# A change to a kernel

A Trainium2 kernel in raw Bass. Each change is traced through the code before it is run; then its result is given, and at the end why.

## The inputs

From the reference program:

~~~python
D_MODEL = 1024
BATCH = 1
SEQ = 1024
DEPTH = 1
MEM_LEN = 256
RW_HEADS = 8
RW_HEAD_DIM = 64
RW_WIDTH = RW_HEADS * RW_HEAD_DIM
DECAY_LORA = 64
AAA_LORA = 64
GATE_LORA = 128
RW_COLS = 3 * RW_WIDTH + DECAY_LORA + AAA_LORA + GATE_LORA
GN_EPS = 64e-5
ML_HEADS = 4
ML_HEAD_DIM = 128
ML_WIDTH = ML_HEADS * ML_HEAD_DIM
ML_CONV = 4
ML_CHUNK = 64
ML_COLS = 4 * ML_WIDTH + 2 * ML_HEADS
ML_NORM_EPS = 1e-6
IN_COLS = RW_COLS + ML_COLS + 2 * D_MODEL
D_FF = 2816
FFN_HALF = 0.5
XA_HEADS = 4
XA_HEAD_DIM = D_MODEL // XA_HEADS
NORM_EPS = 1e-5
kernel_name = "hybrid_rwkv7_mlstm_macaron_memxattn"
~~~

The reference program's inputs, by name, type and shape:

~~~text
x: float32 [1, 1024, 1024]
mem: float32 [1, 256, 1024]
ffn1_norm: float32 [1, 1024]
ffn1_w_gate: float32 [1, 1024, 2816]
ffn1_w_up: float32 [1, 1024, 2816]
ffn1_w_down: float32 [1, 2816, 1024]
mix_norm: float32 [1, 1024]
w_in: float32 [1, 1024, 5896]
rw_mu: float32 [1, 1792]
rw_w0: float32 [1, 512]
rw_w2: float32 [1, 64, 512]
rw_a0: float32 [1, 512]
rw_a2: float32 [1, 64, 512]
rw_g2: float32 [1, 128, 512]
rw_k_k: float32 [1, 512]
rw_k_a: float32 [1, 512]
rw_r_k: float32 [1, 8, 64]
rw_gn_w: float32 [1, 512]
rw_gn_b: float32 [1, 512]
ml_conv_w: float32 [1, 4, 1024]
ml_conv_b: float32 [1, 1024]
ml_i_b: float32 [1, 4]
ml_f_b: float32 [1, 4]
ml_norm: float32 [1, 512]
w_up_rw: float32 [1, 512, 1024]
w_up_ml: float32 [1, 512, 1024]
w_out: float32 [1, 1024, 1024]
xa_norm: float32 [1, 1024]
mem_norm: float32 [1, 1024]
xa_wq: float32 [1, 1024, 1024]
xa_wkv: float32 [1, 1024, 2048]
xa_wo: float32 [1, 1024, 1024]
ffn2_norm: float32 [1, 1024]
ffn2_w_gate: float32 [1, 1024, 2816]
ffn2_w_up: float32 [1, 1024, 2816]
ffn2_w_down: float32 [1, 2816, 1024]
final_norm: float32 [1024]
~~~

## The kernel

This version passes the check below. Parts that the changes do not touch are left out, as marked.

~~~python
from contextlib import ExitStack, nullcontext
import numpy as np
import concourse.bass as bass
from concourse import mybir
P = 128
D = 1024
T = 1024
KD = D // P
HALF = 512
NHALF = T // HALF
MEM = 256
FF = 2816
FFC = FF // P
FF_PARTS = (8, 8, 6)
SEG = 128
NSEG = T // SEG
NH = 8
HD = 64
RC = 4
# ... lines 20 to 23 left out
LEVELS = 7
DEC = SEG + 1
# ... lines 26 to 37 left out
C_ID, C_ONES, C_HONES, C_LOW, C_UP, C_UPEQ, C_LEV = (n * P for n in range(7))
C_ADD = C_LEV + LEVELS * P
# ... lines 40 to 57 left out
        self.next = 0
        assert len(self.where) == self.n
    def sig(self, name):
        assert self.names[self.next % self.n] == name, (name, self.names[self.next % self.n])
        self.next += 1
        return self.sem, 1
    def at(self, name, it):
        return self.sem, (it + 1) * self.n + self.where[name]
# ... lines 66 to 79 stand in the diff
B_DVE = ["dS", "S", "yc", "ve", "g1", "g2", "g3", "y1"]
B_POOL = ["bvb", "ysq", "y2", "y3", "y4"]
M_PE = ["kT", "vT", "S", "num", "dC", "yT"]
M_ACT = ["E", "nm", "ktok", "vtok", "D", "aden", "lnv", "rsv"]
M_DVE = ["P", "qe", "dmax", "rec", "hm", "st", "mv", "ve", "C", "g1", "g2", "g3", "yn", "y1"]
M_POOL = ["arg", "kw", "zg", "dec"]
XP_PE, XP_ACT, XP_DVE = ["S"], ["q", "e"], ["mx", "nmx", "r", "p"]
XO_PE, XO_ACT, XO_DVE = ["T", "O"], ["pt", "hi"], ["lo"]
ROWS_SEQ, ROWS_ACT, FINAL_SEQ = 11, 2, 53
def layer_kernel(nc, a, out):
# ... lines 90 to 106 left out
    def place(group, after, name, shape, dt=F32):
        at = top.get(group, top[after] if after else base)
# ... lines 109 to 132 left out
    def inside(first, byte, name, shape, dt=F32):
        at = top[first] + byte
# ... lines 135 to 151 left out
    dec, cum, Pp, Pi = (place("mix", "small", n, [P, RC, DEC]) for n in ("dec", "cum", "Pp", "Pi"))
    hend, pend = (place("mix", "small", n, [P, RC, 1]) for n in ("hend", "pend"))
# ... lines 154 to 156 left out
    kk, ksq, rkb, ssc, rinv, nw, ga, kmod, alpha, beta, kap, rho, gout, bv, atok, btok, ktok, vtok, W1m = (
        mix(n) for n in ("kk", "ksq", "rkb", "ssc", "rinv", "nw", "ga", "kmod", "alpha", "beta", "kap", "rho", "gout",
                         "bv", "atok", "btok", "ktok", "vtok", "W1m"))
    gu, kka = rkb, nw
    Am, Bm, Mv, Mu, Uf = (mix(n, (P, NH, SEG)) for n in ("Am", "Bm", "Mv", "Mu", "Uf"))
    Ar, Ur, Tr, Wr, Qr = (mix(n, (P, NH, SEG), F32R) for n in ("Ar", "Ur", "Tr", "Wr", "Qr"))
    AL = mix("AL", (P, 2, NH, SEG), F32R)
    Zm, Un = mix("Zm", (P, NH, HD)), mix("Un", (P, NH, HD))
    St, S0s = mix("St", (P, RC, HD)), mix("S0s", (P, RC, HD))
# ... lines 166 to 200 left out
    G = [nc.alloc_psum_tensor(f"G{n}", [P, NHALF, HALF], F32) for n in range(4)]
    def flat(ap):
        return ap.rearrange("p a b -> p (a b)")
    def con(col, n=P, rows=P):
        return cst[0:rows, col:col + n]
    def v1(name, k=0):
        return vec[:, VCOL[name] + k:VCOL[name] + k + 1]
    def vbc(name, width):
        return vec[:, VCOL[name]:VCOL[name] + RC].unsqueeze(2).to_broadcast([P, RC, width])
# ... lines 210 to 254 left out
    f_pe, f_act, f_dve, f_pool = (Steps(sem(n), x) for n, x in (
        ("f_pe", F_PE), ("f_act", F_ACT), ("f_dve", F_DVE), ("f_pool", F_POOL)))
    b_pe, b_act, b_dve, b_pool = (Steps(sem(n), x) for n, x in (
        ("b_pe", B_PE), ("b_act", B_ACT), ("b_dve", B_DVE), ("b_pool", B_POOL)))
    m_pe, m_act, m_dve, m_pool = (Steps(sem(n), x) for n, x in (
        ("m_pe", M_PE), ("m_act", M_ACT), ("m_dve", M_DVE), ("m_pool", M_POOL)))
# ... lines 261 to 264 left out
    ACT_STEPS = (nsq_act, nh_act, mh_act, sp_act, mg_act, l_act, f_act, b_act, m_act, xp_act, xo_act)
    DVE_STEPS = (nsq_dve, nh_dve, mh_dve, rp_dve, cv_dve, sp_dve, mg_dve, f_dve, b_dve, m_dve, xp_dve, xo_dve)
    PE_STEPS = (l_pe, f_pe, b_pe, m_pe, xp_pe, xo_pe)
    POOL_STEPS = (l_pool, f_pool, b_pool, m_pool)
    MIX_FREE, MIX_READY, MIX_DONE = 1, 2, 3
    stream = []
    for f in (1, 2):
# ... lines 272 to 275 left out
        first = 0
        for part, c_ in enumerate(FF_PARTS):
            stream.append(([f"wg{f}", f"wu{f}"], c_, 8, first))
            stream.append(([f"wd{f}_{part}"], KD, c_, 0))
            first += c_
    def runs():
        u = 0
        for names, n, tiles, first in stream:
            yield names, n, tiles, first, u
# ... lines 285 to 318 left out
    def bank_act(n):
        return G[n % 2]
    def bank_dve(n):
        return G[2 + n % 2]
    @block.sync
    def _(sp):
        def segment(ap, i):
# ... lines 326 to 332 stand in the diff
                sp.dma_start(ab[:], rows_d[0:2, :, cols].unsqueeze(0).to_broadcast([P, 2, MH, SEG])).then_inc(rows_in, 16)
                sp.dma_start(tk[:], rows_d[2:4, :, cols].rearrange("k h t -> t k h"),
                             allow_slow_non_contiguous=True).then_inc(rows_in, 16)
            if back:
                sp.wait_ge(*m_dve.at("y1", i - 1))
                sp.dma_start(segment(y_d[RC:KD], i - 1), myo[:]).then_inc(ym_out, 16)
            if front:
                sp.dma_start(zm[:], segment(zml_d, i)).then_inc(zm_in, 16)
        def mixers_io():
            sp.wait_ge(phase_end, 3 * MIX_FREE)
            for k, row in enumerate((arow, erow, grow, mrow)):
                sp.dma_start(rows_d[k], row[:]).then_inc(rows_out, 16)
            sp.wait_ge(rows_out, 4 * 16)
            pipelined(sp, iteration)
            sp.wait_ge(phase_end, 3 * MIX_DONE)
        for names, n, tiles, first, u0 in runs():
            w, m = tiles * P, len(names)
            def load(k, name, idx, u):
                sp.wait_ge(split_made, u + (credit - 1))
                sp.dma_start(raw[:, k, 0:w], a[name][idx]).then_inc(raw_in[k], 16)
# ... lines 353 to 355 left out
            with loop(sp, n // rounds) as i:
                for r in range(rounds):
                    for j, name in enumerate(names):
                        o = r * m + j
                        load((u0 + o) % 2, name, i * rounds + (r + first), i * (rounds * m) + (u0 + o))
    @block.gpsimd
    def _(pool):
# ... lines 363 to 366 left out
        tt = nc.gpsimd.tensor_tensor
        def copies(col, n=NH):
            return con(col).unsqueeze(1).to_broadcast([P, n, P])
# ... lines 370 to 374 left out
        def iteration(i, front, back, more=True):
            F, B, M = f_pool, b_pool, m_pool
            j = i - 1
            def output():
                pool.wait_ge(*b_dve.at("y1", j))
                tt(Ys[:], Ys[:], vbc("rw_gn_w", SEG), ALU.mult).then_inc(*B.sig("y2"))
                pool.wait_ge(*B.at("y2", j))
                tt(Ys[:], Ys[:], bvb[:], ALU.add).then_inc(*B.sig("y3"))
                pool.wait_ge(*B.at("y3", j))
                pool.wait_ge(yr_out, i * 16)
                tt(yo[:], Ys[:], gout[:], ALU.mult).then_inc(*B.sig("y4"))
            if back:
                tt(bvb[:], bv[:], vbc("rw_gn_b", SEG), ALU.add).then_inc(*B.sig("bvb"))
            if front:
                pool.wait_ge(rows_in, i * 32 + 32)
                tt(ab[:, 0], ab[:, 0], copies(C_ADD, MH), ALU.add).then_inc(*M.sig("arg"))
                pool.wait_ge(*f_dve.at("kmod", i))
# ... lines 392 to 394 left out
                pool.wait_ge(*f_act.at("Pi", i))
                tt(kap[:], kmod[:], Pi[:, :, 1:DEC], ALU.mult).then_inc(*F.sig("kap"))
                pool.wait_ge(*b_pe.at("Y", j))
                tt(rho[:], zs[:, 0:4, :], Pp[:, :, 1:DEC], ALU.mult).then_inc(*F.sig("rho"))
            if back:
                pool.wait_ge(*b_dve.at("yc", j))
                tt(ysq[:], Ys[:], Ys[:], ALU.mult).then_inc(*B.sig("ysq"))
# ... lines 402 to 405 left out
            tt(kw[:], mktok[:], Db[:, :, SEG - 1:SEG].to_broadcast([P, MH, SEG]), ALU.mult).then_inc(*M.sig("kw"))
            pool.wait_ge(zm_in, i * 16 + 16)
            tt(zm[:, 12:16, :], zm[:, 12:16, :], vbc("ml_norm", SEG), ALU.mult).then_inc(*M.sig("zg"))
            for n in range(1, MASKED + 1):
                for e, x in enumerate(SETS):
                    if n == 1:
                        pool.wait_ge(*f_dve.at(f"A{x}", i))
                    else:
                        pool.wait_ge(*f_pe.at(f"A0{x}" if n == 2 else f"W{n - 2}{x}", i))
# ... lines 415 to 418 left out
            tt(CN[:], CN[:], Eb[:, :, SEG - 1:SEG].to_broadcast([P, MH, SEG + 1]), ALU.mult).then_inc(*M.sig("dec"))
            if back:
# ... lines 421 to 425 left out
        for names, n, tiles, first, u0 in runs():
            w, total = tiles * P, n * len(names)
            def split(k, u, turn):
                pool.wait_ge(unit_used, u + (credit - 1))
                pool.wait_ge(raw_in[k], turn * 16)
                nc.gpsimd.tensor_tensor(whi[:, k, 0:w], raw[:, k, 0:w], zero[:].to_broadcast([P, w]),
# ... lines 432 to 444 left out
    def _(pe):
# ... lines 446 to 454 left out
        def product(bank, k, tiles, hi, lo, chunk_ready=None):
# ... lines 456 to 473 left out
        def pairs(n, first, body):
            if first:
# ... lines 476 to 481 left out
        def gemm(n, by, tiles=8, hi=hhi, lo=hlo, chunk_ready=None, after_first=None):
            count = c.act if by == "act" else c.dve
            def body(i, first):
                for r in range(min(n, 2)):
# ... lines 486 to 488 left out
                    product(bank, (c.unit + r) % 2, range(tiles), hi, lo,
                            chunk_ready if first and r == 0 else None).then_inc(unit_used, 1)
                    if first and r == 0 and after_first:
# ... lines 492 to 508 left out
        def ffn(nt):
            for part, n in enumerate(FF_PARTS):
                def body(i, first):
                    for r in range(2):
                        act_bank(i * 2 + (c.act + r))
                        unit_ready(i * 4 + (c.unit + 2 * r))
                        product(bank_act(c.act + r), (c.unit + 2 * r) % 2, range(KD), hhi, hlo,
                                norm_chunk if first and r == 0 else None).then_inc(unit_used, 1)
                        if first and r == 0:
# ... lines 518 to 528 left out
        def ahead(i):
            pe.wait_ge(*f_dve.at("Q", i - 1))
            pe.wait_ge(*l_act.at("ad", i))
            for r in range(RC):
                nc.tensor.matmul(G[1][:, 0, r * P:(r + 1) * P], loraw[0:HD, 0, r * P:(r + 1) * P], lora[0:HD, :],
                                 start=True, stop=True)
                last = nc.tensor.matmul(G[1][:, 1, r * P:(r + 1) * P], loraw[HD:P, 0, r * P:(r + 1) * P],
                                        lora[HD:P, :], start=True, stop=True)
            last.then_inc(*l_pe.sig("lora"))
        def iteration(i, front, back, more=True):
            F, B, M = f_pe, b_pe, m_pe
            j = i - 1
            g0, g1, g2, m0, m1 = G[0], G[1], G[2], G[3][:, 0, :], G[3][:, 1, :]
            heads = [(e * RC + r, e, r, slice(e * HD, (e + 1) * HD)) for r in range(RC) for e in range(2)]
# ... lines 543 to 546 left out
            def gram(left, right, dst):
                for n, e, r, rows in heads:
                    last = nc.tensor.matmul(dst[:, e, r * P:(r + 1) * P], left[rows, r, :], right[rows, r, :],
                                            start=True, stop=True)
                return last
# ... lines 552 to 556 left out
            def pair(h):
                return G[3][:, h // 2, h % 2 * (SEG + 1):(h % 2 + 1) * (SEG + 1)]
            def stay_awake(bank, n):
                for _ in range(n):
                    nc.tensor.matmul(bank, idr[:, 0:P], idr[:], start=True, stop=True)
            if front:
                stay_awake(g0[:, 1, :], 6)
                pe.wait_ge(*f_act.at("Zc", i - 1))
                pe.wait_ge(*l_pool.at("sq", i))
                nc.tensor.matmul(g0[:, 0, :], con(C_HONES), flat(ksq[:]), start=True, stop=True).then_inc(*F.sig("ss"))
# ... lines 567 to 595 stand in the diff
                last.then_inc(*B.sig("dS"))
            if front:
                pe.wait_ge(*l_act.at("ta", i))
                pe.wait_ge(*f_pool.at("rkb", i))
                nc.tensor.matmul(g0[:, 1, :], con(C_HONES), flat(rkb[:]), start=True,
                                 stop=True).then_inc(*F.sig("bonus"))
# ... lines 602 to 607 stand in the diff
                pe.wait_ge(*b_dve.at("dS", j))
                pe.wait_ge(*f_dve.at("Q", i - 1))
                turn(g1[:, 1, :], zs[:, 8:12, :]).then_inc(*F.sig("vT"))
                pe.wait_ge(*f_dve.at("bv", i))
                turn(g0[:, 1, :], beta).then_inc(*F.sig("bT"))
                pe.wait_ge(*f_pool.at("kap", i))
                turn(g1[:, 0, :], kap).then_inc(*F.sig("kT"))
            if back:
                pe.wait_ge(*b_act.at("Y1", j))
                nc.tensor.matmul(g2[:, 0, :], con(C_HONES), flat(Ys[:]), start=True, stop=True).then_inc(*B.sig("mean"))
# ... lines 618 to 625 stand in the diff
            if not front:
                return
            pe.wait_ge(*m_act.at("ktok", i))
            for h in range(MH):
                last = nc.tensor.matmul(m0[:, h * SEG:(h + 1) * SEG], zm[:, MH + h, :], zm[:, h, :], start=True, stop=True)
            last.then_inc(*M.sig("S"))
            def four(dst, e, left, right):
                for n in range(e * RC, (e + 1) * RC):
                    last = nc.tensor.matmul(dst[:, e, n % RC * P:(n % RC + 1) * P], left[:, n, :], right(n),
                                            start=True, stop=True)
                return last
            stay_awake(g2[:, 0, :], 3)
            for e, x in enumerate(SETS):
# ... lines 639 to 648 stand in the diff
                    pe.wait_ge(*m_dve.at("qe", i))
                    for h in range(MH):
                        nc.tensor.matmul(pair(h), Pb[:, h, :], mvx[:, h, :], start=True, stop=False)
                        last = nc.tensor.matmul(pair(h), qe[:, h, :], CN[:, h, :], start=False, stop=True)
                    last.then_inc(*M.sig("num"))
                elif n == 3:
                    pe.wait_ge(*m_pool.at("kw", i))
                    pe.wait_ge(*m_dve.at("hm", i))
                    for h in range(MH):
                        last = nc.tensor.matmul(pair(h), kw[:, h, :], mvx[:, h, :], start=True, stop=True)
                    last.then_inc(*M.sig("dC"))
                elif n == 4:
# ... lines 661 to 668 stand in the diff
                    if n <= MASKED:
                        pe.wait_ge(*f_pool.at(f"am{n}{x}", i))
                    elif n == MASKED + 1:
# ... lines 672 to 681 stand in the diff
                mlstm(n)
                pe.wait_ge(*f_act.at(f"Tc{n}b", i))
                four(g0, 1, Tr, lambda n: Wr[:, n, :]).then_inc(*F.sig(f"E{n}b"))
            for x in SETS:
                pe.wait_ge(*f_dve.at(f"U{LEVELS - 1}{x}", i))
            eight(g1, Am, Ur[:].bitcast(F32)).then_inc(*F.sig("F"))
# ... lines 688 to 694 stand in the diff
            if more:
                ahead(i + 1)
            pe.wait_ge(*f_dve.at("Uf", i))
            for n, e, r, rows in heads:
                last = nc.tensor.matmul(g2[rows, 1, r * P:(r + 1) * P], atok[:, r, rows], Uf[:, n, :],
                                        start=True, stop=True)
            last.then_inc(*F.sig("Wst"))
            for n, e, r, rows in heads:
                last = nc.tensor.matmul(g0[:, 0, n * HD:(n + 1) * HD], Bm[:, n, :], vtok[:, r, rows],
                                        start=True, stop=True)
            last.then_inc(*F.sig("Z"))
            for r in range(RC):
                last = nc.tensor.matmul(g2[:, 0, r * P:(r + 1) * P], loraw[:, 1, r * P:(r + 1) * P], gsig[:],
                                        start=True, stop=True)
            last.then_inc(*F.sig("gate"))
        def merge():
            def output_chunk(t):
                pe.wait_ge(*sp_dve.at(f"l{t % 2}", t // 2))
            def body(i, first):
                for r in range(2):
                    for n in range(2):
# ... lines 716 to 722 left out
                        last = product(bank, (c.unit + r) % 2, range(n * RC, (n + 1) * RC),
                                       yhi[:, n * RC:(n + 1) * RC, :], ylo[:, n * RC:(n + 1) * RC, :],
                                       output_chunk if first and r == 0 else None)
# ... lines 726 to 728 left out
        def keys_values():
            for part in range(2):
                with pe.Fori(0, KD // 2) as i:
                    for r in range(2):
# ... lines 733 to 739 left out
                        else:
                            for m in range(2):
                                rows, dst = slice(m * P, (m + 1) * P), bank[:, m, 0:P]
                                for t in range(KD):
                                    wh, wl = whi[:, k, t * P:(t + 1) * P], wlo[:, k, t * P:(t + 1) * P]
                                    nc.tensor.matmul(dst, memhi[:, t, rows], wh, start=t == 0, stop=False)
                                    nc.tensor.matmul(dst, memhi[:, t, rows], wl, start=False, stop=False)
                                    last = nc.tensor.matmul(dst, memlo[:, t, rows], wh, start=False, stop=t == KD - 1)
                        last.then_inc(unit_used, 1)
                c.advance(unit=KD, act=KD)
        def attend(i, front, back):
            g0, g1, g2, g3 = G
            j = i - 1
            if back:
# ... lines 754 to 759 left out
            if front:
                pe.wait_ge(*xp_act.at("e", i - 1))
                pe.wait_ge(*xp_act.at("q", i))
                for h in range(XH):
                    for n in range(2):
                        last = nc.tensor.matmul(flat(g0[:])[:, h * MEM:(h + 1) * MEM], qs[:, 2 * h + n, :],
                                                kTx[:, 2 * h + n, :], start=n == 0, stop=n == 1)
                last.then_inc(*xp_pe.sig("S"))
            if back:
                pe.wait_ge(*xo_act.at("pt", j))
                pe.wait_ge(*xo_dve.at("lo", j - 1))
                for n in range(KD):
                    for m in range(2):
                        last = nc.tensor.matmul(flat(g2[:])[:, n * P:(n + 1) * P], vx[:, m, n * P:(n + 1) * P],
# ... lines 774 to 802 left out
    def _(act):
# ... lines 804 to 814 left out
        def split_chunks(gain, hi, ready, park=False):
            for k in range(KD):
# ... lines 817 to 820 left out
                if gain:
                    activation(hi[:, k, :], x_, ACT.Copy, scale=v1(gain, k)).then_inc(*nh_act.sig(f"c{k % 2}"))
# ... lines 823 to 831 left out
        def norm_root(ms, r):
# ... lines 833 to 837 left out
            activation(r, r, ACT.Exp, scale=-0.5).then_inc(norm_r, 1)
            c.advance(norms=1, dve=1)
        def mem_norm():
# ... lines 841 to 845 left out
            for k in range(KD):
                act.wait_ge(*mh_dve.at(f"h{k % 2}", k // 2))
                activation(memhi[:, k, :], memh[:, k % 2, :], ACT.Copy).then_inc(*mh_act.sig(f"c{k % 2}"))
        def ffn(gain, hi, nms, park=False):
            norm_root(nms, nrx[:])
            for n in FF_PARTS:
                with loop(act, n // 2) as i:
                    for r in range(2):
# ... lines 854 to 856 left out
                        activation(ahi[:, i * 2 + r, :], s1[:], ACT.Copy).then_inc(a_hi, 1)
# ... lines 858 to 909 left out
        def ahead_gate(i):
            activation(gsig[:], zs[:, 13, :], ACT.Tanh, scale=0.5).then_inc(*l_act.sig("gt"))
        def ahead(i, gate=True):
            act.wait_ge(zs_in, i * 16 + 16)
            activation(lora[0:HD, :], zs[0:HD, 12, :], ACT.Tanh).then_inc(*l_act.sig("th"))
            activation(lora[HD:P, :], zs[HD:P, 12, :], ACT.Copy).then_inc(*l_act.sig("ad"))
            act.wait_ge(*l_pe.at("lora", i))
            for r in range(RC):
                last = activation(dec[:, r, 1:DEC], G[1][:, 0, r * P:(r + 1) * P], ACT.Tanh, scale=0.5,
                                  bias=hw0[:, r:r + 1])
            last.then_inc(*l_act.sig("tw"))
            for r in range(RC):
                last = activation(ga[:, r, :], G[1][:, 1, r * P:(r + 1) * P], ACT.Tanh, scale=0.5,
                                  bias=hw0[:, RC + r:RC + r + 1])
            last.then_inc(*l_act.sig("ta"))
            if gate:
                ahead_gate(i)
        def iteration(i, front, back, more=True):
            F, B, M = f_act, b_act, m_act
            j = i - 1
            g0, g1, g2, m0, m1 = G[0], G[1], G[2], G[3][:, 0, :], G[3][:, 1, :]
            if front:
                log_exp_tables()
                act.wait_ge(rows_in, i * 32 + 32)
                act.wait_ge(*m_dve.at("C", i - 1))
                activation(Eb[:], ab[:, 1], ACT.Exp).then_inc(*M.sig("E"))
                activation(nmt[:], tk[:, 1, :], ACT.Exp, scale=-1.0).then_inc(*M.sig("nm"))
                act.wait_ge(*f_dve.at("cc", i))
                activation(flat(Pp[:]), flat(dec[:]), ACT.Exp, scale=-KAPPA).then_inc(*F.sig("P"))
                activation(flat(Pi[:]), flat(dec[:]), ACT.Exp, scale=KAPPA).then_inc(*F.sig("Pi"))
                act.wait_ge(*f_dve.at("ssc", i))
                activation(flat(rinv[:]), flat(ssc[:]), ACT.Ln, scale=2.0 ** 20).then_inc(*F.sig("lnn"))
                act.wait_ge(*F.at("lnn", i))
                activation(flat(rinv[:]), flat(rinv[:]), ACT.Exp, scale=-0.5,
# ... lines 944 to 951 stand in the diff
                    rows = slice(e * HD, (e + 1) * HD)
                    activation(flat(Ys[rows]), g2[rows, e, :], ACT.Copy).then_inc(*B.sig(f"Y{e}"))
            if front:
                for name, dst, src in (("a", atok, g0[:, 0, :]), ("v", vtok, g1[:, 1, :]), ("b", btok, g0[:, 1, :]),
                                       ("k", ktok, g1[:, 0, :])):
                    act.wait_ge(*f_pe.at(f"{name}T", i))
                    if name == "v":
                        act.wait_ge(*b_pe.at("dS", j))
                    activation(flat(dst[:]), src, ACT.Copy).then_inc(*F.sig(f"{name}tok"))
                act.wait_ge(*m_pe.at("kT", i))
                activation(flat(mktok[:]), m0, ACT.Copy).then_inc(*M.sig("ktok"))
                act.wait_ge(*m_pe.at("vT", i))
                activation(mvx[:, :, 0:SEG], m1.rearrange("p (h v) -> p h v", h=MH), ACT.Copy).then_inc(*M.sig("vtok"))
# ... lines 965 to 968 left out
            def output_root():
                act.wait_ge(*b_dve.at("ve", j))
                activation(flat(yrs[:]), flat(yve[:]), ACT.Ln).then_inc(*B.sig("lnv"))
                act.wait_ge(*B.at("lnv", j))
                activation(flat(yrs[:]), flat(yrs[:]), ACT.Exp, scale=-0.5).then_inc(*B.sig("rsv"))
# ... lines 974 to 979 left out
            for e, x in enumerate(SETS):
                act.wait_ge(*f_dve.at(f"A{x}", i))
                activation(half(Ar, e), half(Am, e), ACT.Copy).then_inc(*F.sig(f"Ar{x}"))
            if back:
                output_root()
            for n in range(1, LEVELS):
                for e, x in enumerate(SETS):
                    act.wait_ge(*f_pe.at(f"W{n}{x}", i))
                    activation(half(Wr, e), g1[:, e, :], ACT.Copy).then_inc(*F.sig(f"Wc{n}{x}"))
                    act.wait_ge(*f_pe.at(f"V{n}{x}", i))
                    activation(half(Tr, e), g2[:, e, :], ACT.Copy).then_inc(*F.sig(f"Tc{n}{x}"))
                if n == 1:
                    act.wait_ge(*m_pe.at("num", i))
                    activation(aden[:].rearrange("p (b h) -> p b h", b=2), pairs_of(G[3])[:, :, :, SEG], ACT.Abs).then_inc(
                        *M.sig("aden"))
                if n == 3:
                    act.wait_ge(*m_dve.at("ve", i))
                    activation(mrs[:], mve[:], ACT.Ln).then_inc(*M.sig("lnv"))
                    act.wait_ge(*M.at("lnv", i))
                    activation(mrs[:], mrs[:], ACT.Exp, scale=-0.5).then_inc(*M.sig("rsv"))
            act.wait_ge(*f_pe.at("V", i))
            activation(flat(Tr[:]), flat(g2[:]), ACT.Copy).then_inc(*F.sig("Tc"))
            if more:
                nc.scalar.preload_act_table(ACT.Tanh)
            if more:
                ahead(i + 1, gate=False)
            act.wait_ge(*f_pe.at("Wst", i))
            activation(flat(W1m[:]), g2[:, 1, :], ACT.Copy).then_inc(*F.sig("W1c"))
            act.wait_ge(*f_pe.at("Z", i))
            activation(flat(Zm[:]), g0[:, 0, :], ACT.Copy).then_inc(*F.sig("Zc"))
            act.wait_ge(*f_pe.at("gate", i))
            if back:
                store_output(j)
            activation(flat(gout[:]), g2[:, 0, :], ACT.Copy).then_inc(*F.sig("gev"))
            if more:
                ahead_gate(i + 1)
        def mlstm_rows():
# ... lines 1017 to 1019 left out
            activation(nrow[:], arow[:], ACT.Exp, scale=-1.0).then_inc(act_seq, 1)
# ... lines 1021 to 1023 left out
        def split_load(src, hi):
            with act.Fori(0, KD // 2) as i:
# ... lines 1026 to 1028 left out
                for r in range(2):
                    act.wait_ge(sp_in[r], (i + (c.split + 1)) * 16)
                    activation(hi[:, i * 2 + r, :], ysg[:, r, :], ACT.Copy).then_inc(*sp_act.sig(f"c{r}"))
            c.split += 4
        def merge():
# ... lines 1034 to 1038 left out
            def chunks(i, more):
                for r in range(2):
                    act.wait_ge(*mg_dve.at(f"mo{r}", i))
                    activation(hhi[:, i * 2 + r, :], mo[:, r, :], ACT.Copy).then_inc(*mg_act.sig(f"h{r}"))
# ... lines 1043 to 1048 left out
        def keys_values():
            with act.Fori(0, KD // 2) as i:
                for r in range(2):
                    output_ready(i * 2 + (c.unit + r))
                    activation(kTx[:, i * 2 + r, :], bank_act(c.act + r)[:, 0, 0:MEM], ACT.Copy).then_inc(act_free, 1)
            c.advance(unit=KD, act=KD)
            with act.Fori(0, KD // 2) as i:
                for r in range(2):
                    output_ready(i * 2 + (c.unit + r))
                    activation(vx[:, :, bass.ds((i * 2 + r) * P, P)], bank_act(c.act + r)[:, :, 0:P],
                               ACT.Copy).then_inc(act_free, 1)
            c.advance(unit=KD, act=KD)
        def attend(i, front, back):
            g0, g1, g2, g3 = G
            j = i - 1
            if front:
                act.wait_ge(*xp_pe.at("S", i - 1))
                activation(qs[:], qT[:, :, bass.ds(i * SEG, SEG)], ACT.Copy).then_inc(*xp_act.sig("q"))
            if back:
                act.wait_ge(*xo_pe.at("T", j))
                activation(pxt[:].rearrange("p h m t -> p (h m t)"), flat(g1[:]), ACT.Copy).then_inc(*xo_act.sig("pt"))
            if front:
                act.wait_ge(*xp_dve.at("nmx", i))
                for h in range(XH):
                    last = activation(sx[:, h, :], flat(g0[:])[:, h * MEM:(h + 1) * MEM], ACT.Exp, scale=XA_SCALE,
                                      bias=mx[:, XH + h:XH + h + 1], accum_out=mx[:, 2 * XH + h:2 * XH + h + 1])
                last.then_inc(*xp_act.sig("e"))
            if back:
                act.wait_ge(*xo_pe.at("O", j))
                activation(ahi[:, :, bass.ds(j * SEG, SEG)], flat(g2[:]).rearrange("p (k t) -> p k t", k=KD),
                           ACT.Copy).then_inc(*xo_act.sig("hi"))
# ... lines 1080 to 1126 left out
    def _(dve):
# ... lines 1128 to 1132 left out
        tt, ts, stt = nc.vector.tensor_tensor, nc.vector.tensor_scalar, nc.vector.scalar_tensor_tensor
# ... lines 1134 to 1157 left out
        def residual(scale, gain, hi, lo, t, loaded=None):
            def ready(k):
# ... lines 1160 to 1163 left out
                stt(x_, flat(bank_dve(c.dve + k)[:]), scale, x_, ALU.mult, ALU.add).then_inc(dve_free, 1)
# ... lines 1165 to 1167 left out
        def partial(scale):
            with loop(dve, KD // 2) as i:
                for r in range(2):
                    output_ready(i * 2 + (c.unit + r))
                    x_ = xT[:, i * 2 + r, :]
                    stt(x_, flat(bank_dve(c.dve + r)[:]), scale, x_, ALU.mult, ALU.add).then_inc(dve_free, 1)
# ... lines 1174 to 1264 left out
        def project_gates(first, n):
# ... lines 1266 to 1271 left out
        def newton(S, names, r, v, w, i):
            stt(flat(w[:]), flat(r[:]), -0.5, flat(r[:]), ALU.mult, ALU.mult).then_inc(*S.sig(names[0]))
            dve.wait_ge(*S.at(names[0], i))
            tt(flat(w[:]), flat(w[:]), flat(v[:]), ALU.mult).then_inc(*S.sig(names[1]))
            dve.wait_ge(*S.at(names[1], i))
            stt(flat(r[:]), flat(w[:]), 1.5, flat(r[:]), ALU.add, ALU.mult).then_inc(*S.sig(names[2]))
            dve.wait_ge(*S.at(names[2], i))
        def iteration(i, front, back):
            F, B, M = f_dve, b_dve, m_dve
            j = i - 1
            g0, g1, g2, m0, m1 = G[0], G[1], G[2], G[3][:, 0, :], G[3][:, 1, :]
            def copies(col, n=NH):
                return con(col).unsqueeze(1).to_broadcast([P, n, P])
            def three(ap):
                return ap.rearrange("p (n t) -> p n t", t=SEG)
            def gram(name, dst, src, mask):
                nc.vector.copy_predicated(dst[:], copies(mask).bitcast(U32), three(flat(src[:]))).then_inc(*F.sig(name))
            def output_variance():
                dve.wait_ge(*b_pe.at("var", j))
                ts(flat(yve[:]), g2[:, 1, :], 1.0 / HD, GN_EPS, ALU.mult, ALU.add).then_inc(*B.sig("ve"))
            def output_norm():
                dve.wait_ge(*b_act.at("rsv", j))
                newton(B, ("g1", "g2", "g3"), yrs, yve, ynw, j)
                tt(Ys[:], Ys[:], yrs[:], ALU.mult).then_inc(*B.sig("y1"))
            if front:
# ... lines 1297 to 1304 left out
                tt(dec[:], cum[:], hend[:].to_broadcast([P, RC, DEC]), ALU.subtract).then_inc(*F.sig("cc"))
# ... lines 1306 to 1314 left out
                dve.wait_ge(*f_pe.at("ss", i))
                ts(flat(ssc[:]), g0[:, 0, :], 1e-24, None, ALU.max).then_inc(*F.sig("ssc"))
            if front:
# ... lines 1318 to 1322 left out
                dve.wait_ge(*f_act.at("Pi", i))
                tt(alpha[:], kk[:], Pp[:, :, 0:SEG], ALU.mult).then_inc(*F.sig("alpha"))
                dve.wait_ge(*F.at("kka", i))
                tt(beta[:], kka[:], Pi[:, :, 1:DEC], ALU.mult).then_inc(*F.sig("beta"))
            if back:
                dve.wait_ge(*b_pe.at("dS", j))
                tt(St[:], S0s[:], g1[:, 1, 0:RC * HD].rearrange("p (r v) -> p r v", r=RC), ALU.add).then_inc(*B.sig("dS"))
                dve.wait_ge(*B.at("dS", j))
                tt(St[:], St[:], pend[:].to_broadcast([P, RC, HD]), ALU.mult).then_inc(*B.sig("S"))
            if front:
                dve.wait_ge(*f_pe.at("bonus", i))
                dve.wait_ge(*b_pool.at("bvb", j))
                tt(bv[:], three(g0[:, 1, :]), zs[:, 8:12, :], ALU.mult).then_inc(*F.sig("bv"))
            if back:
                dve.wait_ge(*b_pe.at("mean", j))
                stt(flat(Ys[:]), g2[:, 0, :], -1.0 / HD, flat(Ys[:]), ALU.mult, ALU.add).then_inc(*B.sig("yc"))
            if not front:
                output_variance()
                output_norm()
                return
            dve.wait_ge(*f_pe.at("A", i))
            tt(pend[:], Pp[:, :, DEC - 1:DEC], con(C_ONES, 1).unsqueeze(1).to_broadcast([P, RC, 1]),
               ALU.mult).then_inc(*F.sig("pend"))
            def four(e):
                return slice(e * RC, (e + 1) * RC)
            def first(e):
                dve.wait_ge(*f_pe.at(f"A0{SETS[e]}", i))
                tt(Ur[:, four(e), :], copies(C_ID, RC), three(g1[:, e, :]), ALU.subtract).then_inc(*F.sig(f"U0{SETS[e]}"))
            def update(n, e):
                done = F.sig(f"U{n}{SETS[e]}")
                dve.wait_ge(*f_pe.at(f"E{n}{SETS[e]}", i))
                if n <= MASKED:
                    tt(Ur[:, four(e), :], Ur[:, four(e), :].bitcast(F32), three(g0[:, e, :]), ALU.subtract).then_inc(*done)
                    return
                b = 1 << n
                for top in range(0, P, 2 * b):
                    block = ts(Ur[top:top + b, four(e), top + b:top + 2 * b], three(g0[top:top + b, e, :])[:, :, top + b:top + 2 * b],
                               -1.0, None, ALU.mult)
                block.then_inc(*done)
            for e, x in enumerate(SETS):
                tt(AL[:, 0, four(e), :], three(g1[:, e, :]), copies(C_LEV, RC), ALU.mult).then_inc(*F.sig(f"am0{x}"))
                nc.vector.copy_predicated(Am[:, four(e), :], copies(C_LOW, RC).bitcast(U32),
# ... lines 1365 to 1389 stand in the diff
                    dve.wait_ge(*M.at("dmax", i))
                    nc.vector.reciprocal(aden[:], aden[:]).then_inc(*M.sig("rec"))
                    dve.wait_ge(*M.at("rec", i))
                    tt(hm[:].rearrange("p (b h) v -> p b h v", b=2), pairs_of(G[3])[:, :, :, 0:SEG],
                       aden[:].rearrange("p (b h) -> p b h", b=2).unsqueeze(3).to_broadcast([P, 2, 2, SEG]),
                       ALU.mult).then_inc(*M.sig("hm"))
                    dve.wait_ge(*M.at("hm", i))
# ... lines 1397 to 1405 left out
                    ts(mve[:], mmv[:, :, 1], ML_EPS, None, ALU.add).then_inc(*M.sig("ve"))
                if n == 3:
# ... lines 1408 to 1410 left out
                    tt(CN4, CN4, pairs_of(G[3]), ALU.add).then_inc(*M.sig("C"))
                    dve.wait_ge(*m_act.at("rsv", i))
                    stt(mnw[:], mrs[:], -0.5, mrs[:], ALU.mult, ALU.mult).then_inc(*M.sig("g1"))
                    dve.wait_ge(*M.at("g1", i))
                    tt(mnw[:], mnw[:], mve[:], ALU.mult).then_inc(*M.sig("g2"))
                    dve.wait_ge(*M.at("g2", i))
                    stt(mrs[:], mnw[:], 1.5, mrs[:], ALU.add, ALU.mult).then_inc(*M.sig("g3"))
                    dve.wait_ge(*M.at("g3", i))
# ... lines 1419 to 1431 stand in the diff
            assert c.seq == ROWS_SEQ, c.seq
            dve.wait_ge(x_in, 2 * 16)
            step(ts(grow[:], grow[:], gbias[:, 1:2], None, ALU.add))
            step(ts(ifr[:], ifr[:], gbias[:, 0:1], None, ALU.add))
            step(ts(brow[:], grow[:], 0.0, None, ALU.min))
            dve.wait_ge(act_seq, ROWS_ACT + 3)
            step(tt(brow[:], brow[:], nrow[:], ALU.subtract))
# ... lines 1439 to 1447 left out
            step(tt(erow[:, SEG:T].rearrange("p (n t) -> p n t", n=NSEG - 1),
                    arow[:, SEG:T].rearrange("p (n t) -> p n t", n=NSEG - 1),
                    before.to_broadcast([MH, NSEG - 1, SEG]), ALU.add))
# ... lines 1451 to 1457 left out
        def merge():
            S = mg_dve
            with dve.Fori(0, KD // 2) as i:
                for r in range(2):
                    output_ready(i * 2 + (c.unit + r))
                    dve.wait_ge(sg_in[r], i * 32 + 32)
                    dve.wait_ge(*S.at(f"l{r}", i - 1))
                    banks = [bank_act(c.act + n) if r else bank_dve(c.dve + n) for n in range(2)]
                    tt(mo[:, r, :], sg[:, r, 0, :], flat(banks[0][:]), ALU.mult).then_inc(*S.sig(f"p{r}"))
                    tt(sg[:, r, 1, :], sg[:, r, 1, :], flat(banks[1][:]), ALU.mult).then_inc(*S.sig(f"q{r}"))
                    dve.wait_ge(*S.at(f"q{r}", i))
                    dve.sem_inc(act_free if r else dve_free, 2)
                    tt(mo[:, r, :], mo[:, r, :], sg[:, r, 1, :], ALU.add).then_inc(*S.sig(f"mo{r}"))
                    dve.wait_ge(*mg_act.at(f"h{r}", i))
                    tt(hlo[:, i * 2 + r, :], mo[:, r, :], hhi[:, i * 2 + r, :].bitcast(F32),
                       ALU.subtract).then_inc(*S.sig(f"l{r}"))
            c.advance(unit=KD, act=KD, dve=KD)
        def attend(i, front, back):
            S, (g0, g1, g2, g3) = xp_dve, G
            j = i - 1
            if front:
                dve.wait_ge(*xp_pe.at("S", i))
                nc.vector.reduce_max(mx[:, 0:XH], flat(g0[:]).rearrange("p (h m) -> p h m", h=XH),
                                     AX_X).then_inc(*S.sig("mx"))
                dve.wait_ge(*S.at("mx", i))
                ts(mx[:, XH:2 * XH], mx[:, 0:XH], -XA_SCALE, None, ALU.mult).then_inc(*S.sig("nmx"))
                dve.wait_ge(*xp_act.at("e", i))
                nc.vector.reciprocal(mx[:, 3 * XH:4 * XH], mx[:, 2 * XH:3 * XH]).then_inc(*S.sig("r"))
                dve.wait_ge(*S.at("r", i))
                dve.wait_ge(*xo_pe.at("T", j))
                tt(px[:], sx[:], mx[:, 3 * XH:4 * XH].unsqueeze(2).to_broadcast([P, XH, MEM]),
                   ALU.mult).then_inc(*S.sig("p"))
            if back:
                dve.wait_ge(*xo_act.at("hi", j))
                cols = bass.ds(j * SEG, SEG)
                tt(alo[:, :, cols], flat(g2[:]).rearrange("p (k t) -> p k t", k=KD), ahi[:, :, cols].bitcast(F32),
# ... lines 1494 to 1512 left out
        step(nc.vector.tensor_copy(idr[:].rearrange("p (n t) -> p n t", n=RC),
                                   con(C_ID).unsqueeze(1).to_broadcast([P, RC, P])))
        step(nc.vector.tensor_copy(Am[:], con(C_ID).unsqueeze(1).to_broadcast([P, NH, P])))
        for m in (Bm, Mv, Mu, St, dec, CN):
# ... lines 1517 to 1527 left out
        def queries(first, n):
            for k in range(first, first + n):
# ... lines 1530 to 1548 left out
def constants():
# ... lines 1550 to 1553 left out
    c[:, C_HONES:C_HONES + P] = p // HD == f // HD
    c[:, C_LOW:C_LOW + P] = f < p
    c[:, C_UP:C_UP + P] = p < f
    c[:, C_UPEQ:C_UPEQ + P] = p <= f
    for n in range(LEVELS):
# ... lines 1559 to 1580 left out
        at = 0
# ... lines 1582 to 1616 left out
~~~

## The check

Each version is built for the chip and then run in the instruction-level simulator with its race detector on. The run must end, and the outputs must be finite and agree with the reference within bounds. A version can fail by a data race, a semaphore race, a deadlock, NaN or inf, wrong values, a read of memory that it has not written, or a refusal by the build. The simulator fills memory that was never written with NaN and refuses most reads of bytes that still belong to an earlier tile.

## Change 1, to the kernel above

~~~diff
--- before.py
+++ after.py
@@ -66,14 +66,16 @@
 L_PE, L_ACT, L_POOL = ["lora"], ["th", "ad", "tw", "ta", "gt"], ["kkr", "sq"]
 SETS = ("a", "b")
 MASKED = 4
-F_PE = (["ss", "bonus", "aT", "vT", "bT", "kT", "A", "Mu"] + [f"A0{x}" for x in SETS] + ["Mv", "B"]
-        + [f"{y}{n}{x}" for n in range(1, LEVELS) for ys in (("W", "V"), ("E",)) for x in SETS for y in ys]
-        + ["F", "V", "UQ", "Wst", "Z", "gate"])
+LATE = {5: ["Mu"], 6: ["Mv"]}
+F_PE = (["ss", "bonus", "aT", "vT", "bT", "kT", "A"] + [f"A0{x}" for x in SETS]
+        + [y for n in range(1, LEVELS) for y in [f"W{n}a", f"V{n}a", f"W{n}b", f"V{n}b", f"E{n}a"] + LATE.get(n, [])
+           + [f"E{n}b"]]
+        + ["F", "V", "B", "UQ", "Wst", "Z", "gate"])
 F_ACT = (["P", "Pi", "lnn", "rinv", "atok", "vtok", "btok", "ktok"] + [f"Ar{x}" for x in SETS]
          + [f"{y}{n}{x}" for n in range(1, LEVELS) for x in SETS for y in ("Wc", "Tc")] + ["Tc", "W1c", "Zc", "gev"])
 F_DVE = (["dec", "scan", "hend", "cc", "gs", "av", "gu", "kmod", "ssc", "n1", "n2", "rin", "kk", "kka",
-          "alpha", "beta", "bv", "pend"] + [y for x in SETS for y in (f"am0{x}", f"A{x}")] + ["Mu", "U0a", "Mv", "U0b", "S0s", "B"]
-         + [f"U{n}{x}" for n in range(1, LEVELS) for x in SETS] + ["Q", "Uf"])
+          "alpha", "beta", "bv", "pend"] + [y for x in SETS for y in (f"am0{x}", f"A{x}")] + ["U0a", "U0b"]
+         + [y for n in range(1, LEVELS) for y in [f"U{n}a", f"U{n}b"] + LATE.get(n, [])] + ["Q", "S0s", "B", "Uf"])
 F_POOL = ["rk", "rkb", "kap", "rho"] + [f"am{n}{x}" for n in range(1, MASKED + 1) for x in SETS]
 B_PE = ["U", "Y", "dS", "mean", "var"]
 B_ACT = ["Un", "Y0", "Y1", "lnv", "rsv"]
@@ -326,7 +328,8 @@
             return ap.rearrange("u p t -> p u t")[:, :, bass.ds(i * SEG, SEG)]
         def iteration(i, front, back):
             if front:
-                sp.wait_ge(*f_dve.at("Mu", i - 1))
+                sp.wait_ge(*f_dve.at("Ab", i - 1))
+                sp.wait_ge(*f_pool.at("rho", i - 1))
                 sp.dma_start(zs[:], segment(zrw_d, i)).then_inc(zs_in, 16)
                 sp.wait_ge(*m_act.at("D", i - 1))
                 cols = bass.ds(i * SEG, SEG)
@@ -567,29 +570,28 @@
             if back:
                 pe.wait_ge(*f_act.at("gev", j))
                 for n, e, r, rows in heads:
-                    nc.tensor.matmul(g2[:, e, r * HD:(r + 1) * HD], Uf[:, n, :], Zm[:, n, :], start=r == 0, stop=False,
+                    nc.tensor.matmul(m1[:, n * HD:(n + 1) * HD], Uf[:, n, :], Zm[:, n, :], start=r + e == 0, stop=False,
                                      skip_group_check=True)
                 for n, e, r, rows in heads:
-                    last = nc.tensor.matmul(g2[:, e, r * HD:(r + 1) * HD], W1m[rows, r, :], S0s[rows, r, :],
+                    last = nc.tensor.matmul(m1[:, n * HD:(n + 1) * HD], W1m[rows, r, :], S0s[rows, r, :],
                                             start=False, stop=r == RC - 1, skip_group_check=True)
                 last.then_inc(*B.sig("U"))
-            if back:
-                pe.wait_ge(*b_act.at("Un", j))
                 for n, e, r, rows in heads:
-                    nc.tensor.matmul(g2[rows, e, r * P:(r + 1) * P], vtok[:, r, rows], Mv[:, n, :], start=r == 0,
+                    nc.tensor.matmul(g2[rows, e, r * P:(r + 1) * P], S0s[rows, r, :], rho[rows, r, :], start=r == 0,
                                      stop=False, skip_group_check=True)
                 for n, e, r, rows in heads:
-                    nc.tensor.matmul(g2[rows, e, r * P:(r + 1) * P], Un[:, n, :], Mu[:, n, :], start=False,
+                    nc.tensor.matmul(g2[rows, e, r * P:(r + 1) * P], vtok[:, r, rows], Mv[:, n, :], start=False,
                                      stop=False, skip_group_check=True)
-                for n, e, r, rows in heads:
-                    last = nc.tensor.matmul(g2[rows, e, r * P:(r + 1) * P], S0s[rows, r, :], rho[rows, r, :],
-                                            start=False, stop=r == RC - 1, skip_group_check=True)
-                last.then_inc(*B.sig("Y"))
                 if front:
                     pe.wait_ge(*l_act.at("ta", i))
                 for n, e, r, rows in heads:
                     nc.tensor.matmul(g1[rows, 1, r * HD:(r + 1) * HD], ktok[:, r, rows], vtok[:, r, rows],
                                      start=r == 0, stop=False, skip_group_check=True)
+                pe.wait_ge(*b_act.at("Un", j))
+                for n, e, r, rows in heads:
+                    last = nc.tensor.matmul(g2[rows, e, r * P:(r + 1) * P], Un[:, n, :], Mu[:, n, :], start=False,
+                                            stop=r == RC - 1, skip_group_check=True)
+                last.then_inc(*B.sig("Y"))
                 for n, e, r, rows in heads:
                     last = nc.tensor.matmul(g1[rows, 1, r * HD:(r + 1) * HD], btok[:, r, rows], Un[:, n, :],
                                             start=False, stop=r == RC - 1, skip_group_check=True)
@@ -602,6 +604,7 @@
                 pe.wait_ge(zm_in, i * 16 + 16)
                 pe.wait_ge(*m_dve.at("y1", i - 1))
                 turn(m0, zm[:, MH:2 * MH, :]).then_inc(*M.sig("kT"))
+                pe.wait_ge(*b_act.at("Un", j))
                 turn(m1, zm[:, 2 * MH:3 * MH, :]).then_inc(*M.sig("vT"))
                 pe.wait_ge(*f_dve.at("alpha", i))
                 turn(g0[:, 0, :], alpha).then_inc(*F.sig("aT"))
@@ -618,8 +621,6 @@
             if front:
                 pe.wait_ge(*f_act.at("ktok", i))
                 gram(alpha, beta, g1).then_inc(*F.sig("A"))
-                pe.wait_ge(*f_pool.at("rho", i))
-                gram(beta, rho, g0).then_inc(*F.sig("Mu"))
             if back:
                 pe.wait_ge(*b_pool.at("ysq", j))
                 nc.tensor.matmul(g2[:, 1, :], con(C_HONES), flat(ysq[:]), start=True, stop=True).then_inc(*B.sig("var"))
@@ -639,10 +640,6 @@
                 pe.wait_ge(*f_dve.at(f"am0{x}", i))
                 pe.wait_ge(*f_dve.at(f"A{x}", i))
                 four(g1, e, AL[:, 0], lambda n: idr[:, 0:P]).then_inc(*F.sig(f"A0{x}"))
-            pe.wait_ge(*b_dve.at("ve", j))
-            gram(kap, rho, g2).then_inc(*F.sig("Mv"))
-            pe.wait_ge(*f_dve.at("Mu", i))
-            gram(kap, alpha, g0).then_inc(*F.sig("B"))
             def mlstm(n):
                 if n == 1:
                     pe.wait_ge(*m_act.at("vtok", i))
@@ -661,8 +658,16 @@
                     pe.wait_ge(*m_dve.at("C", i))
                     pe.wait_ge(*m_dve.at("yn", i))
                     turn(m0, hm).then_inc(*M.sig("yT"))
+                    stay_awake(g0[:, 1, :], 2)
+                elif n == 5:
+                    pe.wait_ge(*m_dve.at("y1", i))
+                    pe.wait_ge(*f_pool.at("rho", i))
+                    gram(beta, rho, G[3]).then_inc(*F.sig("Mu"))
+                elif n == 6:
+                    pe.wait_ge(*f_dve.at("Mu", i))
+                    gram(kap, rho, G[3]).then_inc(*F.sig("Mv"))
                 else:
-                    stay_awake(g0[:, 1, :], 3)
+                    stay_awake(g0[:, 1, :], 4)
             for n in range(1, LEVELS):
                 for e, x in enumerate(SETS):
                     pe.wait_ge(*f_dve.at(f"U{n - 1}{x}", i))
@@ -672,10 +677,8 @@
                         pe.wait_ge(*f_act.at(f"Ar{x}", i))
                     four(g1, e, AL[:, n % 2] if n <= MASKED else Ar, lambda n: Ur[:, n, :]).then_inc(*F.sig(f"W{n}{x}"))
                     if n == 1:
-                        pe.wait_ge(*f_dve.at("Mv", i))
+                        pe.wait_ge(*b_dve.at("ve", j))
                     four(g2, e, Ur, lambda n: idr[:, 0:P]).then_inc(*F.sig(f"V{n}{x}"))
-                if n == 1:
-                    pe.wait_ge(*f_dve.at("B", i))
                 stay_awake(g0[:, 1, :], 2)
                 pe.wait_ge(*f_act.at(f"Tc{n}a", i))
                 four(g0, 0, Tr, lambda n: Wr[:, n, :]).then_inc(*F.sig(f"E{n}a"))
@@ -688,7 +691,9 @@
             for n in range(NH):
                 last = nc.tensor.matmul(flat(g2[:])[:, n * P:(n + 1) * P], Ur[:, n, :], idr[:, 0:P], start=True, stop=True)
             last.then_inc(*F.sig("V"))
-            stay_awake(g0[:, 0, :], 8)
+            pe.wait_ge(*f_dve.at("Mv", i))
+            gram(kap, alpha, G[3]).then_inc(*F.sig("B"))
+            stay_awake(g0[:, 0, :], 4)
             pe.wait_ge(*f_act.at("Tc", i))
             pe.wait_ge(*f_dve.at("Q", i))
             eight(g0, Tr, Qr).then_inc(*F.sig("UQ"))
@@ -944,8 +949,7 @@
                            bias=cst[:, C_RSC:C_RSC + 1]).then_inc(*F.sig("rinv"))
             if back:
                 act.wait_ge(*b_pe.at("U", j))
-                activation(Un[:].rearrange("p (e r) v -> p e (r v)", e=2), g2[:, :, 0:RC * HD], ACT.Copy,
-                           scale=-1.0).then_inc(*B.sig("Un"))
+                activation(flat(Un[:]), m1, ACT.Copy, scale=-1.0).then_inc(*B.sig("Un"))
                 act.wait_ge(*b_pe.at("Y", j))
                 act.wait_ge(*b_pool.at("y4", j - 1))
                 for e in range(2):
@@ -1365,25 +1369,16 @@
                                           three(g1[:, e, :])).then_inc(*F.sig(f"A{x}"))
             if back:
                 output_variance()
+            first(0)
+            first(1)
             dve.wait_ge(*m_act.at("D", i))
             dve.wait_ge(*m_pe.at("S", i))
             stt(flat(Pb[:]), m0, ML_SCALE, flat(Db[:]), ALU.mult, ALU.mult).then_inc(*M.sig("P"))
-            gram("Mu", Mu, g0, C_UPEQ)
-            first(0)
-            dve.wait_ge(*f_pe.at("Mv", i))
             stt(flat(qe[:]), zm[:, 0:MH, :].rearrange("p h t -> p (h t)"), ML_SCALE, flat(Eb[:]), ALU.mult,
                 ALU.mult).then_inc(*M.sig("qe"))
-            gram("Mv", Mv, g2, C_UPEQ)
-            first(1)
-            dve.wait_ge(*b_dve.at("S", j))
-            dve.wait_ge(*f_pe.at("B", i))
-            tt(S0s[:], St[:], Pi[:, :, 0:1].to_broadcast([P, RC, HD]), ALU.mult).then_inc(*F.sig("S0s"))
-            gram("B", Bm, g0, C_UP)
             for n in range(1, LEVELS):
                 update(n, 0)
                 update(n, 1)
-                if n == 1 and back:
-                    output_norm()
                 if n == 2:
                     dve.wait_ge(*m_act.at("aden", i))
                     tt(aden[:], aden[:], nmt[:], ALU.max).then_inc(*M.sig("dmax"))
@@ -1419,13 +1414,23 @@
                     for h in range(MH):
                         last = ts(hm[:, h, :], hm[:, h, :], mmv[:, h, 0:1], mrs[:, h:h + 1], ALU.subtract, ALU.mult)
                     last.then_inc(*M.sig("yn"))
-                if n == 5:
+                if n == 4:
                     dve.wait_ge(*m_pe.at("yT", i))
                     dve.wait_ge(*m_pool.at("zg", i))
                     dve.wait_ge(ym_out, i * 16 + 16)
                     tt(myo[:], three(m0), zm[:, 12:16, :], ALU.mult).then_inc(*M.sig("y1"))
+                    if back:
+                        output_norm()
+                if n == 5:
+                    gram("Mu", Mu, G[3], C_UPEQ)
+                if n == 6:
+                    gram("Mv", Mv, G[3], C_UPEQ)
             dve.wait_ge(*f_pe.at("F", i))
             tt(Qr[:], copies(C_ID), three(flat(g1[:])), ALU.subtract).then_inc(*F.sig("Q"))
+            dve.wait_ge(*b_dve.at("S", j))
+            dve.wait_ge(*f_pe.at("B", i))
+            tt(S0s[:], St[:], Pi[:, :, 0:1].to_broadcast([P, RC, HD]), ALU.mult).then_inc(*F.sig("S0s"))
+            gram("B", Bm, G[3], C_UP)
             dve.wait_ge(*f_pe.at("UQ", i))
             tt(flat(Uf[:]), flat(Ur[:]).bitcast(F32), flat(g0[:]), ALU.add).then_inc(*F.sig("Uf"))
         def mlstm_rows():
~~~

### Trace

1. Hunks in order.
 - `F_PE`, `F_DVE`: Mu, Mv, B and S0s take new places in the step counters.
 - SP: the `zs` load waits on `Ab` and `rho` of i-1 instead of `Mu`.
 - PE, back part: U goes to `m1` (G[3] bank 1). The Y terms are reordered, and the `Un` wait sits after the ktok·vtok products.
 - PE, front: a wait on `Un` precedes the vT turn. The early grams Mu, Mv, B and their waits go. Mu and Mv move to `mlstm(5)`, `mlstm(6)`, and B after V, all into G[3]. V1 waits on `ve`.
 - ACT: Un is read from `m1`.
 - DVE: `first(0/1)` come earlier. `y1` and `output_norm` go to n==4, gram Mu to n==5, gram Mv to n==6, S0s and B after Q.

2. Counter order, since `sig` asserts names. PE issues A, A0a, A0b, then per n: Wa, Va, Wb, Vb, Ea, `mlstm(n)`, Eb. With LATE this gives E5a, Mu, E5b and E6a, Mv, E6b, then F, V, B, UQ, Wst, Z, gate. It matches `F_PE`. DVE gives am0a, Aa, am0b, Ab, U0a, U0b, ..., U5a, U5b, Mu, U6a, U6b, Mv, Q, S0s, B, Uf. It matches. `M_DVE` still runs P, qe, ..., yn, y1, and `B_DVE` runs ve, g1, g2, g3, y1. `B_PE` runs U, Y, dS. All agree.

3. Do DVE grams Mu and Mv read before PE has written, as no explicit wait stands there? `update(5, 1)` waits on `f_pe` E5b, which counts one above Mu in the same PE counter. The Trainium skill's TensorE page says matmuls complete in program order, so E5b implies Mu. E6b does the same for Mv. B has its own `dve.wait_ge(*f_pe.at("B", i))`. Ordered.

4. G[3] through one middle iteration. U fills `m1`; ACT reads it, `Un`; PE waits on Un before vT into `m1`. kT goes to `m0`, S to `m0` after `ktok`; DVE P reads `m0`, and num waits on qe, after P, and on vtok. dC waits on hm. yT waits on C and yn. Mu waits on y1(i), which read `m0`, while bank 1 was last read by C. Mv waits on `f_dve` Mu, and B on `f_dve` Mv. The next U overwrites B's bank 1: PE already waited on Uf(i), which DVE issues after B. kT(i+1) into `m0` is behind the same wait. No bank has two users at once.

5. U flags. Head order starts at r=0, e=0, so `start=r + e == 0` fires only on n=0. Its 128 output rows cover four quadrants, so the bits of the whole bank are cleared; by the Trainium skill's PSUM page the other seven column ranges then overwrite first and add second. n*HD spans 0..511, one bank. `flat(Un[:])` is n-major in 64s, the same layout.

6. Y in g2 now starts without waiting on Un. g2[:,0] held gate, read by `gev`, and g2[:,1] held Wst, read by `W1c` earlier on ACT; `gev(j)` is waited on at the top. The start flag sits on the first S0s·rho product per (rows, bank): rows 0-63 with bank 0, rows 64-127 with bank 1, one start each. Mv and Mu terms then add. Y increments after the last Un·Mu. The dS group in g1[:,1] opens before Un, with lora's output released by `ta`, and for the final back-only trip g1 was released by Q. Fine.

7. S0s moved late. Written by DVE in iteration i after B(i). Its earlier readers are U, Y of j (PE, before B(i)) and the DVE dS add, before S(j), which is waited on explicitly. Its next readers on PE, U and Y of i, follow PE's wait on Uf(i), a later count than S0s. Pi(i) column 0 survives: ACT rewrites Pi only after `cc` of i+1, behind S0s on DVE.

8. Do alpha, beta, kap, rho live long enough? DVE rewrites alpha and beta in i+1 after having waited on f_pe B(i). Pool's kap(i+1) waits on Pi(i+1), thus on cc(i+1), thus after DVE's wait on B(i). rho(i+1) waits on Y(i), and Y follows Mv(i) on PE. Aliases in lines 166-200 are left out; nothing printed places another live buffer over these four.

9. `zs` load for i. Readers of i-1: PE vT is ahead of A, which DVE waits on before pend, ahead of U0; but the SP waits on Ab. pend precedes am0a and Ab, so A is covered. bv is on DVE before it. ACT's zs reads, `th`, `ad` and `gt`, precede ktok on ACT, and PE's A waits on ktok. Pool's rho is now waited on directly and rk is before it. Every printed reader is covered. At i=0 the targets are `at(..., -1)`, the same credited form as the replaced wait.

10. `zm` load waits on `y1(i-1)`, now one level earlier. qe precedes it on DVE, zg is waited on, and S, kT, vT precede yT on PE. Closed.

11. g0 and g2 without the old waits. E1a in g0 overwrites aT and the stay-awake products in g0[:,1] overwrite bT; ACT's reads of both precede `ktok`, waited on before A. Stay-awake products in g0[:,1] at level n follow PE's wait on U(n-1)b. V1a and V1b wait on `ve`, and the mean in g2[:,0] was read by yc before ysq, which var waited on. At B, the g0[:,0] stay-awake follows U6a.

12. Cycles. PE at `mlstm(5)` waits on y1(i). DVE does that after U4b, needing E4b and yT, both already issued, zg from Pool ahead of its masks, and `ym_out`, which needs y1(i-1). Then `output_norm` needs ACT's rsv(j), issued before its W1 copy. PE's E5a does not depend on it. Pool's `output()` needs y1(j) at DVE n==4; DVE's C needs Pool's `dec`, which stands before the `if back:` at 420. The calls themselves are in left-out lines; with the call under that `if back:` no cycle forms. ACT's `store_output(j)` comes near the end, after Z, so it meets y4 then. PE waiting on f_dve Mv after V needs only U6b and the gram. DVE's S0s wait on B needs PE past V, free of Q; UQ then needs Q, issued before. No cycle shows.

13. Mu, Mv, Bm as written. Mu(i) and Mv(i) overwrite after Y(j) on PE, transitively behind f_pe Mu and Mv. Bm is read by Z(i) after Uf(i), behind B on DVE. `copy_predicated` reads PSUM as its one tensor with a mask in SBUF, the same operand kinds as before, and eight 128-column products fill both G[3] banks. Legal and fully written.

14. Weighing: counters match, each G[3] handover has a wait, and long-lived operands are protected. The riskiest new access is the next iteration's U into `m1` over B's gram; it closes on `pe.wait_ge(*f_dve.at("Uf", i))` with B ahead of Uf on DVE. What remains is the hidden aliasing and the hidden place of Pool's `output()`. The forecast is a pass.

Verdict before the run: it passes the check (chance of passing: 85 in 100).

### Result

The version failed with a data race.

~~~text
PsumBankConflict: PSUM bank conflict (core 0): PE WRITE(G3) and the earlier PE WRITE(G3) both use PSUM bank 7, partitions 0-31, and nothing orders them: the earlier instruction is PE instruction #5765 and engine PE is only synchronized with PE instructions through #5749. PSUM collision: two Tensor Engine matmuls from different row tiles (stationary operands at SBUF partitions 0 and 64, tiling mode 64x128) write the same PSUM bank quadrant (partitions 0-127 and 0-127) without ordering. The PE array runs different row tiles of one tiling mode concurrently; on trn2 this is NRT error 1004 (PSUM_COLLISION) at 4 or more fp32 columns per matmul and silently wrong sums at 1-2 columns.
Prior Instruction I-4121 :  PE Matmult out=[dt.float32@G3_set+512:[[1024, 128], [1, 64]]] in=[dt.float32@S0s_120_set:[[256, 64], [1, 64]], dt.float32@W1m_105_set:[[512, 64], [1, 128]]] start_tensor_calc=False stop_tensor_calc=False tile_size=(64, 128) tile_position=(0, 0) 
Current Instruction I-4122 :  PE Matmult out=[dt.float32@G3_set+768:[[1024, 128], [1, 64]]] in=[dt.float32@S0s_120_set+16384:[[256, 64], [1, 64]], dt.float32@W1m_105_set+32768:[[512, 64], [1, 128]]] start_tensor_calc=False stop_tensor_calc=False tile_size=(64, 128) tile_position=(64, 0) 
~~~

## Trying a fix

The message names two `W1m`·`S0s` products of U. I-4121 is head n=0 (e=0, partitions 0-63), written at G3 column 512. I-4122 is n=4 (e=1, partitions 64-127), at 512 + 4·64 = 768. Both columns lie in `m1`, bank 7, on all 128 partitions. `heads` alternates e, so adjacent 64-row products use row tiles 0 and 64; queue order does not keep those apart in one bank. The change's `m1[:, n * HD:(n + 1) * HD]` set this off: the old `g2[:, e, ...]` gave each e its own bank. Step 4 looked only for other users of the bank. The repair can restore one bank per row tile. G[3] has two, both free after `Uf`, so U stays out of g2. `gram`, Y and `ahead` already separate banks by e.

~~~diff
--- before.py
+++ after.py
@@ -571,8 +571,8 @@
                 pe.wait_ge(*f_act.at("gev", j))
                 for n, e, r, rows in heads:
-                    nc.tensor.matmul(m1[:, n * HD:(n + 1) * HD], Uf[:, n, :], Zm[:, n, :], start=r + e == 0, stop=False,
+                    nc.tensor.matmul(G[3][:, e, r * HD:(r + 1) * HD], Uf[:, n, :], Zm[:, n, :], start=r == 0, stop=False,
                                      skip_group_check=True)
                 for n, e, r, rows in heads:
-                    last = nc.tensor.matmul(m1[:, n * HD:(n + 1) * HD], W1m[rows, r, :], S0s[rows, r, :],
+                    last = nc.tensor.matmul(G[3][:, e, r * HD:(r + 1) * HD], W1m[rows, r, :], S0s[rows, r, :],
                                             start=False, stop=r == RC - 1, skip_group_check=True)
                 last.then_inc(*B.sig("U"))
@@ -950,5 +950,6 @@
             if back:
                 act.wait_ge(*b_pe.at("U", j))
-                activation(flat(Un[:]), m1, ACT.Copy, scale=-1.0).then_inc(*B.sig("Un"))
+                activation(Un[:].rearrange("p (e r) v -> p e (r v)", e=2), G[3][:, :, 0:RC * HD], ACT.Copy,
+                           scale=-1.0).then_inc(*B.sig("Un"))
                 act.wait_ge(*b_pe.at("Y", j))
                 act.wait_ge(*b_pool.at("y4", j - 1))
~~~

Row tile e now writes only bank e of G[3], and `start=r == 0` opens each bank once. The new use of `m0` follows PE's wait on `Uf`, behind DVE's read of B. The back block waits on `Un` before `kT` overwrites `m0`. ACT reads both banks in head order. No semaphore count changes. The remaining risk is a second fault behind the first, likely hidden aliasing or the reordered Y products. Chance of passing: 81 in 100.

The patched version passed the check.

The run confirms the repair in the simulator; the patched version was not run on a chip. The patch cures the fault and adds no wait. It gives up only U's confinement to `m1`: U now takes bank 0 of G[3] as well. kT was already behind the back block's `Un` wait, so no overlap is lost there. The `Un` wait before vT repeats that wait and orders nothing new.

## Why change 1 failed

The deciding rule, in the message and on the Trainium skill's PSUM page, is that different row tiles must not write one bank × quadrant at the same time; disjoint columns do not help. Before the change, `g2[:, e, r * HD:(r + 1) * HD]` protected these products, because e chose the bank. A chip would be harmed: the page measured error 1004 at four or more columns, and these products have `HD`.

The trace in hindsight. Step 5 missed the fault. It took up the U target, but checked only the start flag, the layout of `Un` and that "n*HD spans 0..511, one bank". One bank was the fault, and the step counted it as in order. Step 4 ended with the false "No bank has two users at once", having compared PE with ACT and DVE only. Step 3's completion order holds, but it does not keep two row tiles from writing one bank at the same time. Step 14 picked U into `m1` as the riskiest access and called it closed by the wait on `Uf`; that wait orders U after DVE's read of B, not U's products among themselves, so its forecast of a pass was wrong.

The printed lines were enough: `rows` is `slice(e * HD, (e + 1) * HD)`, it slices the partitions of `W1m` and `S0s`, and the new target no longer puts e in the bank index. The neighbours kept it: Y goes to `g2[rows, e, ...]`. The dS sums in `g1[rows, 1, ...]` read `ktok[:, r, rows]`, which slices columns and contracts over all 128 partitions.

Step 4's order of the G[3] handovers agrees with the printed waits. The patched version keeps the late Mu, Mv and B.

To carry over. When a change moves matmul outputs to another PSUM bank, list each product's stationary start partition beside its bank: products from different row tiles of one tiling mode, such as K=64 operands at partitions 0 and 64, need separate banks, separate output quadrants, or a wait or an explicit drain between them, even at disjoint columns.
